# A change to a kernel

A Trainium2 kernel in raw Bass. Each change is traced through the code before it is run; then its result is given, and at the end why.

## The inputs

From the reference program:

~~~python
D_MODEL = 1024
BATCH = 1
SEQ = 256
DEPTH = 1
MEM_LEN = 256
EPS = 1e-5
NEG = -1e30
RET_HEADS = 4
RET_DK = 64
RET_DV = 128
RET_CHUNK = 128
MOBA_HEADS = 8
MOBA_HD = 64
MOBA_BLOCK = 256
MOBA_TOPK = 3
MOBA_QCHUNK = 32
MEM_HEADS = 4
MEM_HD = 128
N_BRANCH = 3
N_EXPERTS = 32
TOP_K = 4
D_FF = D_MODEL
SWIGLU_LIMIT = 7.0
SWIGLU_ALPHA = 1.702
MOE_BLOCK = 256
RET_Q = RET_HEADS * RET_DK
RET_V = RET_HEADS * RET_DV
MOBA_W = MOBA_HEADS * MOBA_HD
MEM_W = MEM_HEADS * MEM_HD
IN_SPLITS = (RET_Q, RET_Q, RET_V, RET_V, MOBA_W, MOBA_W, MOBA_W, MEM_W, N_BRANCH * D_MODEL)
D_IN = sum(IN_SPLITS)
SPLIT_POINTS = tuple(int(v) for v in np.cumsum(IN_SPLITS)[:-1])
kernel_name = "hybrid_retention_moba_memory_moe"
_drawn_inputs = setup_inputs
def setup_inputs(seed: int = 0) -> dict:
    key = jax.random.key(seed)
    ks = jax.random.split(key, 24)
    f32 = jnp.float32
    def nrm(k, shape, fan_in):
        return jax.random.normal(k, shape, f32) * (fan_in ** -0.5)
    def gain(k, shape):
        return 1.0 + 0.02 * jax.random.normal(k, shape, f32)
    L = DEPTH
    return {
        "x": jax.random.normal(ks[0], (BATCH, SEQ, D_MODEL), f32),
        "mem": jax.random.normal(ks[1], (BATCH, MEM_LEN, D_MODEL), f32),
        "g_mix": gain(ks[2], (L, D_MODEL)),
        "w_in": nrm(ks[3], (L, D_MODEL, D_IN), D_MODEL),
        "b_gate": 0.01 * jax.random.normal(ks[4], (L, N_BRANCH * D_MODEL), f32),
        "g_ret_out": gain(ks[5], (L, RET_DV)),
        "g_moba_q": gain(ks[6], (L, MOBA_HD)),
        "g_moba_k": gain(ks[7], (L, MOBA_HD)),
        "g_mem": gain(ks[8], (L, D_MODEL)),
        "w_mem_kv": nrm(ks[9], (L, D_MODEL, 2 * MEM_W), D_MODEL),
        "g_mem_q": gain(ks[10], (L, MEM_HD)),
        "g_mem_k": gain(ks[11], (L, MEM_HD)),
        "w_br_ret": nrm(ks[12], (L, RET_V, D_MODEL), RET_V),
        "w_br_moba": nrm(ks[13], (L, MOBA_W, D_MODEL), MOBA_W),
        "w_br_mem": nrm(ks[14], (L, MEM_W, D_MODEL), MEM_W),
        "w_out": nrm(ks[15], (L, D_MODEL, D_MODEL), D_MODEL),
        "g_ffn": gain(ks[16], (L, D_MODEL)),
        "w_router": nrm(ks[17], (L, D_MODEL, N_EXPERTS), D_MODEL),
        "b_router": 0.01 * jax.random.normal(ks[18], (L, N_EXPERTS), f32),
        "w_mlp1": nrm(ks[19], (L, N_EXPERTS, D_MODEL, 2 * D_FF), D_MODEL),
        "b_mlp1": 0.01 * jax.random.normal(ks[20], (L, N_EXPERTS, 2 * D_FF), f32),
        "w_mlp2": nrm(ks[21], (L, N_EXPERTS, D_FF, D_MODEL), D_FF),
        "b_mlp2": 0.01 * jax.random.normal(ks[22], (L, N_EXPERTS, D_MODEL), f32),
    }
def setup_inputs(seed=0):
    import zlib
    import numpy as np
    out = dict(_drawn_inputs(seed))
    spreads = {}
    factors = {'b_gate': 3.87,
     'g_moba_q': 11.473,
     'g_moba_k': 2.851,
     'g_mem': 4.56,
     'g_mem_q': 2.995,
     'g_mem_k': 2.812,
     'b_mlp1': 21.599,
     'b_mlp2': 24.789,
     'g_ret_out': 5.028,
     'b_router': 3.814,
     'g_ffn': 2.829}
    for name, (base, spread) in spreads.items():
        noise = np.random.default_rng([zlib.crc32(name.encode()), seed]).standard_normal(out[name].shape)
        drawn = base * np.exp(spread * noise) if base else spread * noise
        out[name] = __import__('jax').numpy.asarray(drawn.astype(out[name].dtype))
    for name, factor in factors.items():
        out[name] = (out[name] * factor).astype(out[name].dtype)
    return out
~~~

## The kernel

This version passes the check below. Parts that the changes do not touch are left out, as marked.

~~~python
import concourse.bass as bass
from concourse import mybir
from contextlib import ExitStack
F32 = mybir.dt.float32
F32R = mybir.dt.float32r
I32 = mybir.dt.int32
U32 = mybir.dt.uint32
ALU = mybir.AluOpType
ACT = mybir.ActivationFunctionType
AX = mybir.AxisListType
P = 128
S = 256
TT = S // P
D = 1024
KC = D // P
EPS = 1e-5
RET_H, RET_DK, RET_DV = 4, 64, 128
MOBA_H, MOBA_HD = 8, 64
MEM_H, MEM_HD = 4, 128
NE = 32
TOPK = 4
FF2 = 2 * D
LIMIT, ALPHA = 7.0, 1.702
SL = 64
MISC = 4 * P + 160
MAX_ITEMS = NE + (S * TOPK) // SL
G_COLS = 512
GROUPS = [("rqk", KC), ("mq", KC), ("mk", KC), ("cq", KC), ("ck", KC), ("rv", KC), ("cv", KC), ("mv", KC), ("rg", KC)]
GROUPS += [(f"gate{i}", KC) for i in range(6)]
BRANCH_ORDER = [(n, br) for n in range(2) for br in ("moba", "ret", "mem")]
GROUPS += [(f"br_{br}{n}", 4) for n, br in BRANCH_ORDER]
GROUPS += [(f"out{n}", KC) for n in range(2)]
GI = {name: i for i, (name, _) in enumerate(GROUPS)}
W_IN_COL = {"rqk": 0, "rv": 512, "rg": 1024, "mq": 1536, "mk": 2048, "mv": 2560, "cq": 3072,
            **{f"gate{i}": 3584 + 512 * i for i in range(6)}}
UNITS = [(g, hk) for g, (_, kc) in enumerate(GROUPS) for hk in range(kc // 4)]
N_MIX = len(UNITS)
UNITS_DONE = [sum(1 for (gg, _) in UNITS if gg <= g) for g in range(len(GROUPS))]
MIX_RING = 4
NATIVE_GROUPS = ("rqk",)
PIECES = ((0, 2), (2, 4), (4, 8))
PIECE_AT = [k0 for k0, _ in PIECES]
FIRST_W = (((0, 1, 0), (1, 2, 1)), ((2, 4, 2),), ())
SPLIT_UNITS = [m for m, (g, _) in enumerate(UNITS) if GROUPS[g][0] not in NATIVE_GROUPS]
MIX_HL = 2
SPLIT_3 = SPLIT_UNITS.index(UNITS_DONE[GI["gate5"]])
HI_SLOT = [k % MIX_HL if k < SPLIT_3 else (0, 2, 1)[(k - SPLIT_3) % 3] for k in range(len(SPLIT_UNITS))]
HI_LAST = [max([i for i in range(k) if HI_SLOT[i] == HI_SLOT[k]], default=None) for k in range(len(SPLIT_UNITS))]
assert N_MIX % MIX_RING == 0 and HI_SLOT[SPLIT_3 - 1] == MIX_HL - 1
W1U, W2U = 4, 2
IU = W1U + W2U
LOOPED = NE - 2
LOADS = [("up", 0, u) for u in range(W1U)]
for _j in range(1, LOOPED + 1):
    LOADS += [("up", _j, u) for u in range(W1U)] + [("down", _j - 1, v) for v in range(W2U)]
SLOTS_N = 8
LAST_BANK = {(0, 0): 4, (0, 1): 3, (1, 0): 7, (1, 1): 5}
SLOT = {load: n % SLOTS_N for n, load in enumerate(LOADS)}
USE = {load: n // SLOTS_N for n, load in enumerate(LOADS)}
LAST_DOWN = [(len(LOADS) + v) % SLOTS_N for v in range(W2U)]
assert not set(LAST_DOWN) & {SLOT[load] for load in LOADS[-IU:]}
Q_GROUPS = ["rqk", "mq", "mk", "cq", "ck"]
SCORE_COLS = [slice(0, P), slice(P, 384)]
RQK_BANKS = (0, 1, 4, 5)
HEADS = [("moba", h) for h in range(MOBA_H)] + [("mem", h) for h in range(MEM_H)]
NH = len(HEADS)
SLOTS = ["mv", "rg"] + [f"gate{i}" for i in range(6)]
def out_block(a):
    br, h = HEADS[a]
    return (br, h // 2) if br == "moba" else (br, h)
def schedule():
    def splits(g, which=(0, 1)):
        units = [m for m in SPLIT_UNITS if UNITS[m][0] == g]
        return [("split", m) for i, m in enumerate(units) if i in which]
    def tasks(*keys):
        return [("task",) + key for key in keys]
    tiles = range(TT)
    between = {"rqk": [],
               "mq": [],
               "mk": tasks(*[("qT", "mq", t) for t in tiles], ("ret_s", 0), ("ret_s", 1)),
               "cq": tasks(*[("qT", "mk", t) for t in tiles]),
               "ck": tasks(*[("qT", "cq", t) for t in tiles]),
               "rv": tasks(*[("qT", "ck", t) for t in tiles]),
               "cv": tasks(("ret_o", 0), ("ret_s", 2), ("ret_s", 3))}
    steps = []
    for g in ("rqk", "mq", "mk", "cq", "ck", "rv", "cv"):
        if g == "cv":
            steps += splits(GI[g] + 1, (0,)) + [("group", g)] + between[g] + splits(GI[g] + 1, (1,))
        else:
            steps += splits(GI[g] + 1) + [("group", g)] + between[g]
    for s, g in enumerate(SLOTS):
        last = g == SLOTS[-1]
        steps += splits(GI[g] + 1) + splits(GI[g] + 2) if last else splits(GI[g] + 1, (0,))
        if 0 < s <= NH // 2:
            steps += [("exp", 2 * s - 1), ("sums", 2 * s - 2), ("sums", 2 * s - 1)]
        steps += [("group", g)]
        if g == "mv":
            steps += tasks(("ret_o", 1))
        steps += tasks(*[("pv",) + key for key in dict.fromkeys(out_block(a) for a in (2 * s - 4, 2 * s - 3) if 0 <= a < NH)])
        steps += tasks(*[("pT", a) for a in (2 * s - 2, 2 * s - 1) if 0 <= a < NH])
        if g == "gate4":
            steps += [("silu",)]
        if not last:
            steps += splits(GI[g] + 1, (1,))
        if g == "gate4":
            steps += [("gates", (0, 1, 2))]
        if 2 * s < NH:
            steps += tasks(("sc", 2 * s), ("sc", 2 * s + 1)) + [("exp", 2 * s)]
        if g == "gate5":
            steps += tasks(*[("oT", "ret", t) for t in tiles])
    rest = SPLIT_UNITS[SPLIT_3 + 2:]
    for i, (n, br) in enumerate(BRANCH_ORDER):
        steps += [("split", rest.pop(0)), ("group", f"br_{br}{n}")]
        if i == 4:
            steps += tasks(*[("yT", 0, t) for t in tiles])
    steps += [("group", "out0")] + tasks(*[("yT", 1, t) for t in tiles]) + [("rest", "out0")]
    steps += [("split", rest.pop(0)), ("split", rest.pop(0)), ("half", "out0")]
    steps += [("group", "out1")] + tasks(*[("xT", t, 0) for t in tiles])
    steps += [("half", "out1")] + tasks(*[("xT", t, 1) for t in tiles]) + tasks(("pos",))
    assert not rest and sorted(s[1] for s in steps if s[0] == "split") == SPLIT_UNITS
    return steps
LATE = [("cnt",), ("off",), ("tabT",), ("tab",)] + [("b2", t, n) for t in range(TT) for n in range(2)]
END = IU
LATE_END = 3
LATE_PE = {(0, 0): LATE[1:3], (LATE_END, END): LATE[3:]}
LATE_DVE = {(LATE_END, END): LATE[3:]}
NORMS = ["x", "mem", "mq", "mk", "cq", "ck", "ret0", "ret1", "x2"]
SQUARES = [2, 2, 1, 1, 1, 1, 1, 1, 4]
SUMS = [0, 0, 1, 1, 1, 1, 1, 1, 1]
ROUTE = ["lg0", "lg1", "max0", "max1", "mi0", "mi1", "if", "oh0", "oh1", "m0", "m1", "nv", "rse", "w4", "ow0", "ow1",
         "g0", "g1", "g3", "n", "off", "offr", "s1", "s2", "s3", "t1", "t2", "u1", "u2", "u3", "si", "sz",
         "posi", "gi", "bsel", "it"]
PARTS = [s[1:] for s in schedule() if s[0] == "task" and s[1] in ("pv", "oT", "yT")]
RI = {n: i + 1 for i, n in enumerate(ROUTE)}
STEPS = schedule()
TASKS = {s[1:]: n for n, s in enumerate([s for s in STEPS if s[0] == "task"])}
N_TASKS = len(TASKS)
# ... lines 138 to 167 left out
def build(nc, a, out):
    ctx = ExitStack()
    with ctx:
        def sem(name):
            return ctx.enter_context(nc.semaphore(name))
        def sb(name, shape, dt=F32, scope=ctx):
            return scope.enter_context(nc.sbuf_tensor(name, shape, dt))
# ... lines 175 to 183 left out
        X = sb("X", [P, TT, D])
# ... lines 185 to 197 left out
        ident, before, ones, slotn = (misc[:, i * P:(i + 1) * P] for i in range(4))
# ... lines 199 to 226 left out
        MG = sb("MG", [P, TT, NE])
# ... lines 228 to 230 left out
        PG = sb("PG", [P, 2, TT, MAX_ITEMS])
# ... lines 232 to 243 left out
        V = {g: sb(f"V_{g}", [P, TT, 512], scope=mix) for g in ("rv", "cv", "mv", "rg")}
# ... lines 245 to 248 left out
        PT = [PTs[:, i * 512:(i + 1) * 512] for i in range(4)]
# ... lines 250 to 264 left out
        memT = gates[:, 0, D:3 * D].rearrange("p (k s) -> p k s", s=S)
# ... lines 266 to 274 left out
        XG = sb("XG", [P, KC, SL])
        AT = sb("AT", [P, KC, SL])
        Y = sb("Y", [P, 512])
        R = sb("R", [P, 512])
# ... lines 279 to 281 left out
        SG = sb("SG", [P, TT, SL])
        SS = sb("SS", [P, TT, 2 * SL])
        ST = sb("ST", [P, S])
        BL = sb("BL", [P, 4, SL], F32R)
        ends = sb("b2_and_alibi", [P, 2048 + 1536 - 128 - 4 * 256 + 128])
        SS2 = ends[:, 0:256].rearrange("p (t s) -> p t s", t=TT)
        STL = ends[:, 256:768]
        AT2 = ends[:, 768:1280].rearrange("p (k s) -> p k s", s=SL)
        Y2 = ends[:, 1280:1792]
# ... lines 291 to 293 left out
        PS = ctx.enter_context(nc.psum_tensor("PS", [P, 4096], F32))
        banks = [PS[:, i * 512:(i + 1) * 512] for i in range(8)]
        pair = [PS[:, i * 1024:(i + 1) * 1024].rearrange("p (t n) -> p t n", t=TT) for i in range(2)]
        def bank(key):
            return banks[4 + TASKS[key] % 4]
# ... lines 299 to 303 left out
        memT_in = sem("memT_in")
# ... lines 305 to 327 left out
        wh_done, wl_done = sem("wh_done"), sem("wl_done")
        hTh_done, hTl_done = sem("hTh_done"), sem("hTl_done")
        part_high = sem("part_high")
        bias_in = [sem(f"bias_in{i}") for i in range(2)]
# ... lines 332 to 334 left out
        zeroed = sem("zeroed")
        up_used, down_used = sem("up_used"), sem("down_used")
        sg_done = sem("sg_done")
        ss_mat = sem("ss_mat")
        st_pe, st_act = sem("st_pe"), sem("st_act")
        ga_pe, rows_act, xt_pe, xg = sem("ga_pe"), sem("rows_act"), sem("xt_pe"), sem("xg")
        swi = sem("swi")
        sgm = sem("sgm")
        tr_pe, at = sem("tr_pe"), sem("at")
        yc = sem("yc")
        sc_pe, sc_add = sem("sc_pe"), sem("sc_add")
        last_part = [sem(f"last_part{i}") for i in range(2)]
        end_act, end_dve = sem("end_act"), sem("end_dve")
        out_dma = sem("out_dma")
        N_CONST, N_BCAST = 1, 3
        gains_in, alibi_in = sem("gains_in"), sem("alibi_in")
        def sigmoid_gate(act, i):
            act.wait_ge(pair_sem(f"gate{i}"), GI[f"gate{i}"] // 2 + 1)
            act.activation(gates[:, :, 512 * i:512 * i + 512], gates[:, :, 512 * i:512 * i + 512], ACT.Sigmoid).then_inc(sig_done, 1)
        def mix_high_part(m):
            return mix_hi[HI_SLOT[SPLIT_UNITS.index(m)]]
        def in_sbuf(eng, key):
            n = TASKS[key]
            eng.wait_ge(bank_read[n % 4], n // 4 + 1)
        def late_in_sbuf(eng, key):
            n = LATE.index(key)
            eng.wait_ge(late_read[n % 2], n // 2 + 1)
        def late_bank(key):
            return banks[6 + LATE.index(key) % 2]
        def read_sem(key):
            return bank_read[TASKS[key] % 4]
        def pair_sem(g):
            return pair_free[GI[g] % 2]
        def weight_tile(kind, j, u):
            if isinstance(j, int):
                load = (kind, j, u)
                return ring[SLOT[load]], ring_in[SLOT[load]], 16 * (USE[load] + 1)
            load = (kind, LOOPED if kind == "up" else LOOPED - 1, u)
            return ring[SLOT[load]], ring_in[SLOT[load]], 16 * j + 16 * (USE[load] + 1 - load[1])
        def last_down_tile(v):
            n = len(LOADS) + v
            return ring[LAST_DOWN[v]], ring_in[LAST_DOWN[v]], 16 * (n // SLOTS_N + 1)
        def scatter_bank(t, n):
            return banks[(7, 3, 2, 6)[2 * t + n]]
        def number_of_items(eng):
            late_in_sbuf(eng, ("off",))
            return eng.value_load(items[0:1, MAX_ITEMS:MAX_ITEMS + 1], min_val=0, max_val=MAX_ITEMS - NE - 1) + NE
        def mixer_source(g, hk):
            name = GROUPS[g][0]
            if name in W_IN_COL:
                w, c = a["w_in"][0], W_IN_COL[name]
            elif name in ("ck", "cv"):
                w, c = a["w_mem_kv"][0], 512 * (name == "cv")
            elif name.startswith("br_"):
                w, c = a[{"ret": "w_br_ret", "moba": "w_br_moba", "mem": "w_br_mem"}[name[3:-1]]][0], 512 * int(name[-1])
            else:
                w, c = a["w_out"][0], 512 * int(name[-1])
            return w[512 * hk:512 * hk + 512, c:c + 512].rearrange("(k p) n -> p k n", p=P)
        block = ctx.enter_context(nc.Block())
        @block.sync
        def _(sp):
            for m, (g, hk) in enumerate(UNITS):
# ... lines 397 to 416 left out
                if m == 5:
                    sp.dma_start(memT, a["memT"]).then_inc(memT_in, 16)
            w1, w2 = a["w_mlp1"][0], a["w_mlp2"][0]
            def mixer_left(slot):
# ... lines 421 to 433 left out
            def slot_free(n):
                if n < SLOTS_N:
                    mixer_left(n)
                else:
                    kind, j, u = LOADS[n - SLOTS_N]
                    if kind == "up":
                        sp.wait_ge(up_used, W1U * j + u + 1)
                    else:
                        sp.wait_ge(down_used, W2U * j + u + 1)
            def load_w1(e, u, tile, landed):
                sp.dma_start(tile[:, :], w1[e, 2 * u * P:(2 * u + 2) * P, :].rearrange("e (p k) n -> p (e k n)", k=2)).then_inc(landed, 16)
            def load_w2(e, v, tile, landed):
                sp.dma_start(tile[:, :], w2[e, 4 * v * P:(4 * v + 4) * P, :].rearrange("e (p k) n -> p (e k n)", k=4)).then_inc(landed, 16)
# ... lines 447 to 453 left out
            def expert(j):
                return bass.ds(sp.value_load(items[0:1, bass.ds(j, 1)], min_val=0, max_val=NE - 1), 1)
            def load_item(j):
                e = expert(j)
                for u in range(W1U):
                    sp.wait_ge(up_used, W1U * (j - 1) + u + 1)
                    tile, landed, _ = weight_tile("up", j, u)
                    load_w1(e, u, tile, landed)
                e = expert(j - 1)
                for v in range(W2U):
                    sp.wait_ge(down_used, W2U * (j - 2) + v + 1)
                    tile, landed, _ = weight_tile("down", j - 1, v)
                    load_w2(e, v, tile, landed)
# ... lines 467 to 471 left out
            for v in range(W2U):
                kind, j, u = LOADS[len(LOADS) + v - SLOTS_N]
                sp.wait_ge(*((up_used, W1U * j + u + 1) if kind == "up" else (down_used, W2U * j + u + 1)))
                tile, landed, _ = last_down_tile(v)
                if v < W2U - 1:
                    load_w2(e, v, tile, landed)
                else:
                    for c, n, part_in in ((0, 2, landed), (2, 1, last_part[0]), (3, 1, last_part[1])):
                        rows = w2[e, 4 * v * P:(4 * v + 4) * P, :].rearrange("e (p k) n -> p (e k) n", k=4)
                        sp.dma_start(tile[:, c * D:(c + n) * D].rearrange("p (k n) -> p k n", k=n), rows[:, c:c + n, :]).then_inc(part_in, 16)
            for t in range(TT):
                sp.wait_ge(end_dve, t + 1)
# ... lines 484 to 487 left out
            def load_router(pool):
                pool.dma_start(gffn[:, :], a["g_ffn"][0:1, :].to_broadcast([P, D])).then_inc(bcast_in, 16)
                pool.dma_start(brt[:, :], a["b_router"][0:1, :].to_broadcast([P, NE])).then_inc(bcast_in, 16)
                pool.dma_start(wr[:, :, :], a["w_router"][0].rearrange("(k p) e -> p k e", p=P)).then_inc(bcast_in, 16)
            def normalised(h):
                if HEADS[h][0] == "moba":
                    pool.wait_ge(rcp_done, h + 1)
                else:
                    in_sbuf(pool, ("sc", h))
                for it in range(TT):
                    cols = SCORE_COLS[it] if HEADS[h][0] == "moba" else slice(it * S, (it + 1) * S)
                    ins = pool.tensor_scalar(probs[h % 4][:, cols], probs[h % 4][:, cols], smx[:, 3, 2 * h + it:2 * h + it + 1], None, ALU.mult)
                ins.then_inc(norm_done, 1)
# ... lines 501 to 522 left out
        def _(act):
            def roots(name, count, n):
                i = NORMS.index(name)
                act.wait_ge(sq_done, sum(SQUARES[:i + 1]))
                if SUMS[i]:
                    act.wait_ge(ss_done, sum(SUMS[:i + 1]))
                act.activation(stat[:, 1, 16 * i:16 * i + count], stat[:, 0, 16 * i:16 * i + count], ACT.Sqrt,
                               bias=eps, scale=1.0 / n).then_inc(sd_done, 1)
            def head_roots(name, heads, n):
                i, e = NORMS.index(name), TT * (name == "ck")
                act.wait_ge(sq_done, sum(SQUARES[:i + 1]))
                act.wait_ge(ss_done, sum(SUMS[:i + 1]))
                act.wait_ge(eps2_done, 1 + (name == "ck"))
                for t in range(TT):
                    cols = slice(16 * i + t * heads, 16 * i + (t + 1) * heads)
                    ins = act.activation(stat[:, 1, cols], stat[:, 0, cols], ACT.Sqrt, bias=eps2[:, e + t:e + t + 1], scale=1.0 / n)
                ins.then_inc(sd_done, 1)
            def row_squares(name, src):
                i = NORMS.index(name)
                for t in range(TT):
                    if sum(SQUARES[:i]) + t:
                        act.wait_ge(sq_done, sum(SQUARES[:i]) + t)
                    act.activation(sq, src[:, t, :], ACT.Square,
                                   accum_out=stat[:, 0, 16 * i + t:16 * i + t + 1]).then_inc(sq_done, 1)
                roots(name, TT, D)
            def load_table(func, column):
                act.activation(spare[:, column:column + 1], spare[:, 0:1], func)
            def mix_high(m):
                k = SPLIT_UNITS.index(m)
                act.wait_ge(raw_in[m % MIX_RING], 16 * (m // MIX_RING + (m % MIX_RING >= 2)))
                if HI_LAST[k] is not None:
                    act.wait_ge(unit_used, SPLIT_UNITS[HI_LAST[k]] + 1)
                elif k >= SPLIT_3:
                    act.wait_ge(silu_done, 2)
                    act.wait_ge(task_done, TASKS[("pv",) + out_block(MOBA_H - 1)] + 1)
                act.activation(mix_high_part(m)[:, :], raw[m % MIX_RING][:, :], ACT.Copy).then_inc(wh_done, 1)
            act.wait_ge(warm, 1)
            load_table(ACT.Sqrt, 1)
            act.wait_ge(hTf_done, len(PIECES))
            act.activation(hTh[:, :, :], hTf, ACT.Copy).then_inc(hTh_done, 1)
            for step in STEPS:
                if step[0] == "split":
# ... lines 565 to 592 left out
                elif step[0] == "group":
# ... lines 594 to 600 left out
                    if g == "mk":
                        act.wait_ge(hTf_done, len(PIECES) + 1)
                        act.activation(mTh[:, :, :], hTf, ACT.Copy).then_inc(hTh_done, 1)
                    if g in ("mq", "mk", "cq", "ck"):
                        act.wait_ge(unit_used, UNITS_DONE[GI[g]])
# ... lines 606 to 624 left out
                else:
# ... lines 626 to 633 left out
                    elif kind == "pT":
# ... lines 635 to 637 left out
                        if h >= 4:
                            act.wait_ge(task_done, TASKS[("pv",) + out_block(h - 4)] + 1)
                        act.activation(PT[h % 4][:, 0:n], b[:, 0:n], ACT.Copy).then_inc(read_sem(key), 1)
                    elif kind == "pv":
                        br, c = key[1:]
                        act.wait_ge(task_done, TASKS[key] + 1)
                        act.activation(oTp[br][0][:, c, :], b[:, 0:S], ACT.Copy).then_inc(part_high, 1)
                    elif kind == "oT":
                        br, t = key[1:]
# ... lines 647 to 649 left out
                    elif kind == "yT":
                        n, t = key[1:]
                        act.wait_ge(task_done, TASKS[key] + 1)
                        act.activation(hTh[:, 4 * n:4 * n + 4, t * P:(t + 1) * P], b.rearrange("p (c s) -> p c s", s=P),
                                       ACT.Copy).then_inc(part_high, 1)
                    elif kind == "xT":
                        t, kk = key[1:]
# ... lines 657 to 672 left out
                if step == ("group", "br_moba0"):
                    act.wait_ge(task_done, TASKS[("pv",) + out_block(NH - 1)] + 1)
                    for half in range(2):
                        act.dma_start(b1raw[32 * half:32 * half + 32, :], a["b_mlp1"][0]).then_inc(b1_in, 16)
                if step == ("group", "br_mem1"):
                    load_table(ACT.Sqrt, 1)
                    act.wait_ge(b1_in, 32)
                    act.activation(b1s[0:64, :], b1raw, ACT.Copy).then_inc(b1h, 1)
                for n, t in {("half", "out0"): [(0, 0), (0, 1)], ("group", "out1"): [(1, 0)], ("task", "xT", 0, 1): [(1, 1)]}.get(step, []):
                    act.wait_ge(x2_done, TT * n + t + 1)
# ... lines 683 to 685 left out
            def gathered_rows(i):
                act.wait_ge(ga_pe, i + 1)
                act.activation(R[:, :], banks[3], ACT.Copy).then_inc(rows_act, 1)
            def output_rows(i):
                act.wait_ge(down_used, W2U * (i + 1))
                act.activation(Y[:, :], banks[2], ACT.Copy).then_inc(yc, 1)
            def scatter_matrix(i):
                act.wait_ge(st_pe, i + 1)
                act.activation(ST[:, :], banks[6][:, 0:S], ACT.Copy).then_inc(st_act, 1)
            def activations(j):
                act.wait_ge(tr_pe, j + 1)
                act.activation(AT[:, :, :].rearrange("p (h c) s -> p h c s", h=2),
                               banks[5].rearrange("p (c h s) -> p h c s", h=2, s=SL), ACT.Copy).then_inc(at, 1)
            def body(j):
                later = not isinstance(j, int) or j >= 1
                act.wait_ge(swi, 4 * j + 1)
                act.activation(sig, glu, ACT.Sigmoid, scale=ALPHA).then_inc(sgm, 1)
                gathered_rows(j + 1)
                if later:
                    output_rows(j - 1)
                    scatter_matrix(j - 1)
                activations(j)
# ... lines 708 to 714 left out
            act.wait_ge(swi, 4 * j + 1)
            act.activation(sig, glu, ACT.Sigmoid, scale=ALPHA).then_inc(sgm, 1)
            act.wait_ge(st_pe, j)
            act.activation(STL, banks[6], ACT.Copy).then_inc(st_act, 1)
            act.wait_ge(tr_pe, j + 1)
            act.activation(AT2.rearrange("p (h c) s -> p h c s", h=2),
                           banks[1].rearrange("p (c h s) -> p h c s", h=2, s=SL), ACT.Copy).then_inc(at, 1)
            output_rows(j - 1)
            act.wait_ge(down_used, W2U * (j + 1))
            act.activation(Y2, banks[0], ACT.Copy).then_inc(yc, 1)
            for t in range(TT):
                act.wait_ge(sc_pe, 4 * (j - 1) + 2 * t + 1)
                act.activation(X[:, t, 0:512], banks[LAST_BANK[t, 0]], ACT.Copy).then_inc(end_act, 1)
            for t in range(TT):
                act.wait_ge(end_act, t + 1)
                act.dma_start(out[0, t * P:(t + 1) * P, 0:512], X[:, t, 0:512]).then_inc(out_dma, 16)
        @block.vector
        def _(dve):
            def linked(ins, s, value):
                ins.then_inc(s, 1)
                dve.wait_ge(s, value)
            def reciprocal_roots(name, count):
                i = NORMS.index(name)
                dve.wait_ge(sd_done, i + 1)
                linked(dve.reciprocal(stat[:, 2, 16 * i:16 * i + count], stat[:, 1, 16 * i:16 * i + count]), rs_done, i + 1)
                return stat[:, 2, 16 * i:16 * i + count]
            def row_roots(name):
                i = NORMS.index(name)
                reciprocal_roots(name, TT)
                sd = stat[:, 1, 16 * i:16 * i + TT]
                dve.scalar_tensor_tensor(eps2[:, TT * i:TT * (i + 1)], sd, EPS, sd, ALU.mult, ALU.mult).then_inc(eps2_done, 1)
            def with_gain(src, k0, k1, c):
                dve.tensor_tensor(hTf[:, k0:k1, :], src[:, k0:k1, :],
                                  gcol[:, c + k0:c + k1].rearrange("p (c o) -> p c o", o=1).to_broadcast([P, k1 - k0, S]),
                                  ALU.mult).then_inc(hTf_done, 1)
            rx2 = stat[:, 2, 16 * NORMS.index("x2"):16 * NORMS.index("x2") + TT]
            def gather_matrix(i):
                for t in range(TT):
                    dve.tensor_scalar(SG[:, t, :], slotn[:, 0:SL], posi[:, t, bass.ds(i, 1)], rx2[:, t:t + 1],
                                      ALU.is_equal, ALU.mult).then_inc(sg_done, 1)
                dve.tensor_scalar(BL[0:64, 0:4:3, :], ones[0:64, 0:2 * SL].rearrange("p (a s) -> p a s", a=2), bsel[:, bass.ds(i, 1)],
                                  None, ALU.mult).then_inc(sg_done, 1)
            def token_rows(t, n):
                half = slice(512 * n, 512 * n + 512)
                dve.wait_ge(x2_done, TT * n + t + 1)
                dve.wait_ge(task_done, TASKS[("yT", 1, TT - 1)] + 1)
                dve.tensor_tensor(hx[:, t, half], X[:, t, half], gffn[:, half], ALU.mult).then_inc(xt_done, 1)
            def mix_low(m):
                k = SPLIT_UNITS.index(m)
                dve.wait_ge(wh_done, k + 1)
                dve.tensor_tensor(rest[m % MIX_RING][:, :], raw[m % MIX_RING][:, :], mix_high_part(m)[:, :].bitcast(F32), ALU.subtract)\
                    .then_inc(wl_done, 1)
# ... lines 767 to 772 left out
            dve.wait_ge(hTh_done, 1)
            dve.tensor_tensor(hTl[:, :, :], hTf, hTh[:, :, :].bitcast(F32), ALU.subtract).then_inc(hTl_done, 1)
            for step in STEPS:
                if step[0] == "split":
# ... lines 777 to 780 left out
                if step[0] == "sums":
                    h = step[1]
                    cols = slice(2 * h, 2 * h + 2)
                    dve.wait_ge(exp_done, 2 * h + 2)
                    dve.reciprocal(smx[:, 3, cols], smx[:, 2, cols])\
                        .then_inc(rcp_done if HEADS[h][0] == "moba" else read_sem(("sc", h)), 1)
                    continue
                if step[0] == "silu":
# ... lines 789 to 792 left out
                if step[0] in ("group", "half"):
# ... lines 794 to 799 left out
                        row_roots("x")
                        dve.tensor_tensor(rx_sq[:, :], rx, rx, ALU.mult).then_inc(rx_sq_done, 1)
                        dve.wait_ge(unit_used, UNITS_DONE[GI[g]])
                        for c in (0, 2):
                            b = RQK_BANKS[c]
                            ins = dve.tensor_copy(qTs[g][:, c:c + 2, :],
                                                  PS[:, 512 * b:512 * b + 1024].rearrange("p (c n) -> p c n", c=2)[:, :, 0:S])
                        ins.then_inc(free, 1)
                    if g == "mq":
                        dve.wait_ge(hTl_done, 1)
                        dve.wait_ge(memT_in, 16)
                        with_gain(memT, 0, KC, KC)
                        row_roots("mem")
                    if g == "mk":
                        dve.wait_ge(hTh_done, 2)
                        dve.tensor_tensor(mTl[:, :, :], hTf, mTh[:, :, :].bitcast(F32), ALU.subtract).then_inc(hTl_done, 1)
                    if g in ("mq", "mk", "cq", "ck"):
                        i, hd = NORMS.index(g), (MOBA_HD if g[0] == "m" else MEM_HD)
                        heads = 512 // hd
                        dve.wait_ge(sq_done, sum(SQUARES[:i + 1]))
                        dve.tensor_reduce(stat[:, 0, 16 * i:16 * i + TT * heads], sq.rearrange("p (g d) -> p g d", d=hd),
                                          AX.X, ALU.add).then_inc(ss_done, 1)
                        r = reciprocal_roots(g, TT * heads)
                        q = Q_GROUPS.index(g)
                        if q >= 3:
                            dve.wait_ge(task_done, TASKS[("qT", Q_GROUPS[q - 2], 1)] + 1)
                        dve.tensor_tensor(tq[q % 2][:, :, :].rearrange("p t (h d) -> p (t h) d", d=hd),
                                          P2.rearrange("p t (h d) -> p (t h) d", d=hd),
                                          r.rearrange("p (g o) -> p g o", o=1).to_broadcast([P, TT * heads, hd]),
                                          ALU.mult).then_inc(free, 1)
                    elif g.startswith("gate"):
                        i = int(g[-1])
                        dve.wait_ge(bias_in[i % 2], 16 * (i // 2 + 1))
                        dve.wait_ge(unit_used, UNITS_DONE[GI[g]])
                        for t in range(TT):
                            ins = dve.scalar_tensor_tensor(gates[:, t, 512 * i:512 * i + 512], P2[:, t, :], rx[:, t:t + 1], bg[:, i % 2, :],
                                                           ALU.mult, ALU.add)
                            if t:
                                ins.then_inc(free, 1)
                    elif g.startswith("br_"):
                        n, br = int(g[-1]), g[3:-1]
                        gate = 2 * {"ret": 0, "moba": 1, "mem": 2}[br] + n
                        col = 512 * gate
                        half = slice(512 * n, 512 * n + 512)
                        dve.wait_ge(unit_used, UNITS_DONE[GI[g]])
                        dve.wait_ge(sig_done, gate + 2)
# ... lines 846 to 854 left out
                    elif g.startswith("out"):
                        n = int(g[-1])
                        half = slice(512 * n, 512 * n + 512)
                        rows = {("half", "out0"): [0, 1], ("group", "out1"): [0], ("half", "out1"): [1]}.get(step, [])
                        for t in rows:
# ... lines 860 to 882 left out
                elif kind == "ret_s":
                    h = key[1]
                    dve.wait_ge(task_done, TASKS[key] + 1)
                    if h == 0:
                        dve.wait_ge(table_in, 16)
                        dve.wait_ge(hTl_done, 2)
                    if h >= 2:
                        dve.wait_ge(task_done, TASKS[("ret_o", h // 2 - 1)] + 1)
# ... lines 891 to 1001 left out
            def scatter_matrix(i, matrix):
                for t in range(TT):
                    dve.tensor_scalar(matrix[:, t, :], slotn, posi[:, t, bass.ds(i, 1)], gi[:, t, bass.ds(i, 1)],
                                      ALU.is_equal, ALU.mult).then_inc(ss_mat, 1)
            def gathered(i):
                dve.wait_ge(xt_pe, i + 1)
                dve.tensor_copy(XG[:, :, :].rearrange("p (h c) s -> p h c s", h=2),
                                banks[4].rearrange("p (c h s) -> p h c s", h=2, s=SL)).then_inc(xg, 1)
            def add(i, q):
                t, n = q // 2, q % 2
                dve.wait_ge(sc_pe, 4 * i + (q + 1))
                dve.tensor_tensor(X[:, t, 512 * n:512 * n + 512], X[:, t, 512 * n:512 * n + 512], scatter_bank(t, n), ALU.add)\
                    .then_inc(sc_add, 1)
            def late_task(key):
# ... lines 1016 to 1026 left out
                elif kind == "off":
# ... lines 1028 to 1039 left out
                    linked(dve.scalar_tensor_tensor(selw[:, 1, NE:], sel[2], 3.0, selw[:, 1, NE:], ALU.mult, ALU.add), rout, RI["u2"])
                    dve.tensor_scalar(selw[:, 1, NE:], selw[:, 1, NE:], -float(SL), None, ALU.mult).then_inc(rout, 1)
                    dve.tensor_copy(selw[:, 0, 0:NE], ident[0:NE, 0:NE]).then_inc(rout, 1)
                    dve.memset(selw[:, 1, 0:NE], 0.0).then_inc(rout, 1)
# ... lines 1044 to 1068 left out
            def gated_unit(j):
                dve.wait_ge(up_used, W1U * (j + 1))
                dve.tensor_scalar(glu, PS[:, 0:1024:2], LIMIT, None, ALU.min).then_inc(swi, 1)
                dve.tensor_scalar(lin, PS[:, 1:1024:2], LIMIT, -LIMIT, ALU.min, ALU.max).then_inc(swi, 1)
                dve.wait_ge(swi, 4 * j + 2)
                dve.scalar_tensor_tensor(lin, lin, 1.0, glu, ALU.add, ALU.mult).then_inc(swi, 1)
                dve.wait_ge(swi, 4 * j + 3)
                dve.wait_ge(sgm, j + 1)
                dve.tensor_tensor(act_t, lin, sig, ALU.mult).then_inc(swi, 1)
# ... lines 1078 to 1085 left out
            with dve.Fori(LATE_END + 1, n_items - 1) as j:
                body(j)
            j = n_items - 1
            for q in range(4):
                add(j - 2, q)
            dve.wait_ge(up_used, W1U * j + 1)
            scatter_matrix(j - 1, SS)
            scatter_matrix(j, SS2)
            gated_unit(j)
            for t in range(TT):
                dve.wait_ge(sc_pe, 4 * (j - 1) + 2 * t + 2)
                dve.tensor_tensor(X[:, t, 512:D], X[:, t, 512:D], banks[LAST_BANK[t, 1]], ALU.add).then_inc(end_dve, 1)
        @block.tensor
        def _(pe):
            def keep_warm(count):
                for _ in range(count):
                    pe.transpose(pair[GI["out1"] % 2][:, 0, 0:P], ident, ident)
            pe.wait_ge(warm, 2)
            for _ in range(8):
                pe.matmul(banks[7][:, 0:P], warm_tile, warm_tile, start=True, stop=True)
            unit = 0
            for step in STEPS:
                if step[0] in ("split", "exp", "sums", "silu", "gates"):
                    continue
                if step[0] in ("group", "half", "rest"):
                    g = step[1]
                    gi_, kc = GI[g], dict(GROUPS)[g]
                    if g == "mq":
                        pe.wait_ge(hTl_done, 1)
                    if g == "ck":
                        pe.wait_ge(hTl_done, 2)
                    if g == "rqk":
                        for k in range(KC):
                            w = raw[k // 4][:, :].rearrange("p (k n) -> p k n", k=4)[:, k % 4, :]
                            if k in PIECE_AT:
# ... lines 1121 to 1172 left out
                def transposes(src, blocks=4):
                    for c in range(blocks):
                        mm = pe.transpose(b[:, c * P:(c + 1) * P], src(c), ident)
                    return mm
# ... lines 1177 to 1319 left out
            def gather(i):
                pe.wait_ge(sg_done, 3 * i + 2)
                for t in range(TT):
                    for n in range(2):
                        mm = pe.matmul(banks[3][n * SL:(n + 1) * SL, :], SG[:, t, :], hx[:, t, n * 512:(n + 1) * 512],
                                       start=(t == 0), stop=(t == 1))
                mm.then_inc(ga_pe, 1)
            def token_transposes(i):
                pe.wait_ge(rows_act, i + 1)
                for c in range(4):
                    mm = pe.transpose(banks[4][:, c * P:(c + 1) * P], R[:, 2 * P * (c // 2) + c % 2:2 * P * (c // 2 + 1):2], ident)
                mm.then_inc(xt_pe, 1)
            def biases(i, halves=(0, 1)):
                pe.wait_ge(sg_done, 3 * (i + 1))
                for n in halves:
                    pe.matmul(banks[n], BL[:, 0:2, :].rearrange("p a s -> p (a s)"), b1s[:, n * 512:(n + 1) * 512],
                              start=True, stop=False)
                    pe.matmul(banks[n], BL[:, 2:4, :].rearrange("p a s -> p (a s)"), b1s[:, D + n * 512:D + (n + 1) * 512],
                              start=False, stop=False)
            def up(j, u):
                tile, landed, count = weight_tile("up", j, u)
                pe.wait_ge(landed, count)
                for c in range(2):
                    for n in range(2):
                        for h in range(2):
                            cols = slice(c * FF2 + h * D + n * 512, c * FF2 + h * D + (n + 1) * 512)
                            mm = pe.matmul(PS[h * SL:(h + 1) * SL, n * 512:(n + 1) * 512], XG[:, 2 * u + c, :], tile[:, cols],
                                           start=False, stop=(u == W1U - 1 and c == 1))
                mm.then_inc(up_used, 1)
            def down_products(tile, parts, out, v, c):
                for n in range(2):
                    mm = pe.matmul(out[n * SL:(n + 1) * SL, :], parts[:, 4 * v + c, :],
                                   tile[:, c * D + n * 512:c * D + (n + 1) * 512],
                                   start=(v == 0 and c == 0), stop=(v == W2U - 1 and c == 3))
                return mm
            def down(j, v):
                tile, landed, count = weight_tile("down", j, v)
                pe.wait_ge(landed, count)
                for c in range(4):
                    mm = down_products(tile, AT, banks[2], v, c)
                mm.then_inc(down_used, 1)
            def scatter_transposes(i):
                pe.wait_ge(ss_mat, 2 * (i + 1))
                for t in range(TT):
                    mm = pe.transpose(banks[6][:, t * P:(t + 1) * P], SS[:, t, :], ident)
                mm.then_inc(st_pe, 1)
            def act_transposes(j, out):
                pe.wait_ge(swi, 4 * (j + 1))
                for c in range(4):
                    mm = pe.transpose(out[:, c * P:(c + 1) * P], act_t[:, c:512:4], ident)
                mm.then_inc(tr_pe, 1)
            def scatter(i):
                pe.wait_ge(yc, i + 1)
                pe.wait_ge(st_act, i + 1)
                for t in range(TT):
                    for n in range(2):
                        rows = slice(n * SL, (n + 1) * SL)
                        pe.matmul(scatter_bank(t, n), ST[rows, t * P:(t + 1) * P], Y[rows, :], start=True, stop=True).then_inc(sc_pe, 1)
            def body(j):
                looped = not isinstance(j, int) or j >= 2
# ... lines 1380 to 1423 left out
            for u in range(W1U):
# ... lines 1425 to 1428 left out
                if u in (1, 2):
                    t = u - 1
                    pe.matmul(banks[LAST_BANK[t, 0]], ident, X[:, t, 0:512], start=True, stop=False)
            pe.wait_ge(ss_mat, 2 * (j + 1))
            for i, matrix in enumerate((SS, SS2)):
                for t in range(TT):
                    mm = pe.transpose(banks[6][:, i * S + t * P:i * S + (t + 1) * P], matrix[:, t, :], ident)
            mm.then_inc(st_pe, 1)
            quarters = [(t, n) for t in range(TT) for n in range(2)]
            for v in range(W2U):
                if v == 1:
                    act_transposes(j, banks[1])
                down(j - 1, v)
            pe.wait_ge(at, j + 1)
            for v in range(W2U):
                tile, landed, count = last_down_tile(v)
                if v == 1:
                    pe.wait_ge(yc, j)
                    pe.wait_ge(st_act, j)
                    for t, n in quarters:
                        rows = slice(n * SL, (n + 1) * SL)
                        pe.matmul(banks[LAST_BANK[t, n]], STL[rows, t * P:(t + 1) * P], Y[rows, :], start=(n == 1), stop=False)
                pe.wait_ge(landed, count)
                for c in range(4):
                    if v == W2U - 1 and c >= 2:
                        pe.wait_ge(last_part[c - 2], 16)
                    mm = down_products(tile, AT2, banks[0], v, c)
                mm.then_inc(down_used, 1)
            pe.wait_ge(yc, j + 1)
            for t, n in quarters:
                rows = slice(n * SL, (n + 1) * SL)
                pe.matmul(banks[LAST_BANK[t, n]], STL[rows, S + t * P:S + (t + 1) * P], Y2[rows, :], start=False, stop=True)\
                    .then_inc(sc_pe, 1)
NAMES = ["x", "mem", "g_mix", "w_in", "b_gate", "g_ret_out", "g_moba_q", "g_moba_k", "g_mem", "w_mem_kv", "g_mem_q", "g_mem_k",
         "w_br_ret", "w_br_moba", "w_br_mem", "w_out", "g_ffn", "w_router", "b_router", "w_mlp1", "b_mlp1", "w_mlp2", "b_mlp2"]
def kernel(x, mem, g_mix, w_in, b_gate, g_ret_out, g_moba_q, g_moba_k, g_mem, w_mem_kv, g_mem_q, g_mem_k, w_br_ret, w_br_moba,
           w_br_mem, w_out, g_ffn, w_router, b_router, w_mlp1, b_mlp1, w_mlp2, b_mlp2):
    import numpy as np
    import concourse.bacc as bacc
# ... lines 1468 to 1470 left out
    arrays = {n: np.ascontiguousarray(v) for n, v in given.items()}
    cols = [arrays[n][0].reshape(KC, P).T for n in ("g_mix", "g_mem", "g_ffn")]
    cols += [np.tile(arrays[n][0], P // arrays[n].shape[1])[:, None] for n in ("g_moba_q", "g_moba_k", "g_mem_q", "g_mem_k", "g_ret_out")]
    arrays["gains"] = np.ascontiguousarray(np.concatenate(cols, 1))
    for n in ("g_mix", "g_mem", "g_moba_q", "g_moba_k", "g_mem_q", "g_mem_k", "g_ret_out"):
        del arrays[n]
    for n in ("x", "mem"):
        arrays[n + "T"] = np.ascontiguousarray(arrays[n][0].T.reshape(KC, P, S).transpose(1, 0, 2))
    arrays["decay"], arrays["alibi"], arrays["misc"] = host_constants()
    nc = bacc.Bacc("TRN2", target_bir_lowering=False, num_devices=1)
    aps = {n: nc.dram_tensor(f"in_{n}", v.shape, mybir.dt.from_np(v.dtype), kind="ExternalInput").ap() for n, v in arrays.items()}
    out = nc.dram_tensor("out", (1, S, D), F32, kind="ExternalOutput").ap()
# ... lines 1483 to 1486 left out
~~~

## The check

Each version is built for the chip and then run in the instruction-level simulator with its race detector on. The run must end, and the outputs must be finite and agree with the reference within bounds. A version can fail by a data race, a semaphore race, a deadlock, NaN or inf, wrong values, a read of memory that it has not written, or a refusal by the build. The simulator fills memory that was never written with NaN and refuses most reads of bytes that still belong to an earlier tile.

## Change 1, to the kernel above

~~~diff
--- before.py
+++ after.py
@@ -91,8 +91,6 @@
     for s, g in enumerate(SLOTS):
         last = g == SLOTS[-1]
         steps += splits(GI[g] + 1) + splits(GI[g] + 2) if last else splits(GI[g] + 1, (0,))
-        if 0 < s <= NH // 2:
-            steps += [("exp", 2 * s - 1), ("sums", 2 * s - 2), ("sums", 2 * s - 1)]
         steps += [("group", g)]
         if g == "mv":
             steps += tasks(("ret_o", 1))
@@ -105,7 +103,8 @@
         if g == "gate4":
             steps += [("gates", (0, 1, 2))]
         if 2 * s < NH:
-            steps += tasks(("sc", 2 * s), ("sc", 2 * s + 1)) + [("exp", 2 * s)]
+            steps += tasks(("sc", 2 * s), ("sc", 2 * s + 1))
+            steps += [("exp", 2 * s), ("exp", 2 * s + 1), ("sums", 2 * s), ("sums", 2 * s + 1)]
         if g == "gate5":
             steps += tasks(*[("oT", "ret", t) for t in tiles])
     rest = SPLIT_UNITS[SPLIT_3 + 2:]
@@ -344,6 +343,7 @@
         yc = sem("yc")
         sc_pe, sc_add = sem("sc_pe"), sem("sc_add")
         last_part = [sem(f"last_part{i}") for i in range(2)]
+        y2_right = sem("y2_right")
         end_act, end_dve = sem("end_act"), sem("end_dve")
         out_dma = sem("out_dma")
         N_CONST, N_BCAST = 1, 3
@@ -721,7 +721,7 @@
                            banks[1].rearrange("p (c h s) -> p h c s", h=2, s=SL), ACT.Copy).then_inc(at, 1)
             output_rows(j - 1)
             act.wait_ge(down_used, W2U * (j + 1))
-            act.activation(Y2, banks[0], ACT.Copy).then_inc(yc, 1)
+            act.activation(Y2[:, 0:256], banks[0][:, 0:256], ACT.Copy).then_inc(yc, 1)
             for t in range(TT):
                 act.wait_ge(sc_pe, 4 * (j - 1) + 2 * t + 1)
                 act.activation(X[:, t, 0:512], banks[LAST_BANK[t, 0]], ACT.Copy).then_inc(end_act, 1)
@@ -806,9 +806,6 @@
                                                   PS[:, 512 * b:512 * b + 1024].rearrange("p (c n) -> p c n", c=2)[:, :, 0:S])
                         ins.then_inc(free, 1)
                     if g == "mq":
-                        dve.wait_ge(hTl_done, 1)
-                        dve.wait_ge(memT_in, 16)
-                        with_gain(memT, 0, KC, KC)
                         row_roots("mem")
                     if g == "mk":
                         dve.wait_ge(hTh_done, 2)
@@ -827,6 +824,10 @@
                                           P2.rearrange("p t (h d) -> p (t h) d", d=hd),
                                           r.rearrange("p (g o) -> p g o", o=1).to_broadcast([P, TT * heads, hd]),
                                           ALU.mult).then_inc(free, 1)
+                        if g == "mq":
+                            dve.wait_ge(hTl_done, 1)
+                            dve.wait_ge(memT_in, 16)
+                            with_gain(memT, 0, KC, KC)
                     elif g.startswith("gate"):
                         i = int(g[-1])
                         dve.wait_ge(bias_in[i % 2], 16 * (i // 2 + 1))
@@ -1092,6 +1093,8 @@
             scatter_matrix(j - 1, SS)
             scatter_matrix(j, SS2)
             gated_unit(j)
+            dve.wait_ge(down_used, W2U * (j + 1))
+            dve.tensor_copy(Y2[:, 256:512], banks[0][:, 256:512]).then_inc(y2_right, 1)
             for t in range(TT):
                 dve.wait_ge(sc_pe, 4 * (j - 1) + 2 * t + 2)
                 dve.tensor_tensor(X[:, t, 512:D], X[:, t, 512:D], banks[LAST_BANK[t, 1]], ALU.add).then_inc(end_dve, 1)
@@ -1439,22 +1442,26 @@
                 if v == 1:
                     act_transposes(j, banks[1])
                 down(j - 1, v)
+            def scatter_last_but_one(quarters):
+                for t, n in quarters:
+                    rows = slice(n * SL, (n + 1) * SL)
+                    pe.matmul(banks[LAST_BANK[t, n]], STL[rows, t * P:(t + 1) * P], Y[rows, :], start=(n == 1), stop=False)
             pe.wait_ge(at, j + 1)
             for v in range(W2U):
                 tile, landed, count = last_down_tile(v)
-                if v == 1:
+                if v == 0:
                     pe.wait_ge(yc, j)
                     pe.wait_ge(st_act, j)
-                    for t, n in quarters:
-                        rows = slice(n * SL, (n + 1) * SL)
-                        pe.matmul(banks[LAST_BANK[t, n]], STL[rows, t * P:(t + 1) * P], Y[rows, :], start=(n == 1), stop=False)
+                    scatter_last_but_one(quarters[:2])
                 pe.wait_ge(landed, count)
                 for c in range(4):
                     if v == W2U - 1 and c >= 2:
                         pe.wait_ge(last_part[c - 2], 16)
                     mm = down_products(tile, AT2, banks[0], v, c)
                 mm.then_inc(down_used, 1)
+            scatter_last_but_one(quarters[2:])
             pe.wait_ge(yc, j + 1)
+            pe.wait_ge(y2_right, 1)
             for t, n in quarters:
                 rows = slice(n * SL, (n + 1) * SL)
                 pe.matmul(banks[LAST_BANK[t, n]], STL[rows, S + t * P:S + (t + 1) * P], Y2[rows, :], start=False, stop=True)\
~~~

### Trace

1. Hunks in order.
- H1: removes `("exp", 2s-1)`, `("sums", 2s-2)`, `("sums", 2s-1)` from before the group of slot s.
- H2: after `sc 2s`, `sc 2s+1` adds `exp 2s`, `exp 2s+1`, `sums 2s`, `sums 2s+1`. Touches `exp_done`, `rcp_done`, `bank_read`, `smx`, `probs`.
- H3: new semaphore `y2_right`.
- H4: ScalarE copies only `banks[0][:, 0:256]` to `Y2[:, 0:256]`, increments `yc`.
- H5: removes two waits and `with_gain(memT, 0, KC, KC)` from the head of VectorE's `mq` block.
- H6: puts them at the end of that block. Touches `hTf`, `hTf_done`, `hTl_done`, `memT_in`.
- H7: VectorE waits `down_used`, copies `banks[0][:, 256:512]` to `Y2[:, 256:512]`, increments `y2_right`.
- H8: the scatter of item j-1 is split into `quarters[:2]` before `v == 0` and `quarters[2:]` after the last down matmul; TensorE waits `y2_right`. Banks 4, 3, 7, 5.

2. H1 and H2 by hand. NH = 12, so `2 * s < NH` holds for s = 0..5.
- Old: `exp` even 0..10 at s = 0..5, `exp` odd 1..11 and `sums` 0..11 at s = 1..6.
- New: s = 0 gives exp 0, 1, sums 0, 1; s = 3 gives 6, 7; s = 5 gives 10, 11; s = 6, 7 give none.
- Each head still appears once and in ascending order. `dve.wait_ge(exp_done, 2 * h + 2)` runs from 2 to 24 as before.
- No `task` step moves, so `TASKS`, `bank(key)` and `n // 4 + 1` are unchanged.

3. What do the moved steps cross? Between the end of slot s and their old place in slot s+1 stands only `splits(GI[g] + 1, (0,))`. `last` is s = 7, where no exp or sums existed. So `exp 2s+1` and both `sums` now precede one `split`. Can this form a cycle? `sums` waits on `exp_done`, raised by ScalarE's exp steps, which now stand ahead of `mix_high` in ScalarE's queue. The exps follow the `sc` tasks of slot s, and TensorE skips `split`, `exp` and `sums` steps, so the `sc` tasks come before the group that needs that split. `mix_high` waits on `raw_in` and `unit_used` of earlier units. Nothing printed makes an exp depend on the later split. The exp body and the `sc` handlers are left out.

4. H5 and H6. The removed block carried `hTl_done >= 1` and `memT_in >= 16`; both return in H6 directly ahead of `with_gain`. Did `row_roots("mem")` lean on them? It reads `stat` behind `dve.wait_ge(sd_done, i + 1)`, which stays. `hTf_done` reaches `len(PIECES) + 1` = 4 later, at the end of `mq`. Its consumer is ScalarE at group `mk`: `act.wait_ge(hTf_done, len(PIECES) + 1)`. The VectorE `mq` block waits on `sq_done` and `sd_done` of norm `mq`, raised in ScalarE's `mq` steps, which precede `mk`. No cycle follows. The overwrite of `hTf` is still behind `hTl_done >= 1`, which itself followed `hTh_done >= 1`. Whether `hTf` or `memT` alias a buffer used in that block depends on definitions left out; `memT` lies in `gates`, which the gate groups write long after.

5. H4 and H7, counts. With j = n_items - 1, items 0..j each add W2U = 2 to `down_used`; for n_items = 34, j = 33, the final value is 68 = `W2U * (j + 1)`. The VectorE wait is reachable and equals the ScalarE wait. Both halves of `Y2` are written before TensorE reads `Y2[rows, :]`: left behind `yc >= j + 1`, right behind `y2_right >= 1`. Shapes are [128, 256] fp32 on both sides; PSUM to SBUF is legal for `tensor_copy`.

6. H7, neighbours on VectorE. Before it stands `gated_unit(j)`, whose last `swi` increment (4(j+1)) releases `act_transposes(j, banks[1])`, then `at`, then the last down matmuls, then `down_used` = 68. All that VectorE owes TensorE up to the last down matmuls is issued before the new wait. After it come the adds behind `sc_pe`, which TensorE raises after `y2_right`. The chain has no loop.

7. H4 against H7, the bank. Are the two reads of `banks[0]` ordered?
- ScalarE: `act.wait_ge(down_used, W2U * (j + 1))`, then `act.activation(Y2[:, 0:256], banks[0][:, 0:256], ACT.Copy)`.
- VectorE: `dve.wait_ge(down_used, W2U * (j + 1))`, then `dve.tensor_copy(Y2[:, 256:512], banks[0][:, 256:512])`.
- `banks[0]` is `PS[:, 0:512]`, one 2 KiB bank. Columns 0:256 are bytes 0..1023, columns 256:512 bytes 1024..2047, each over all 128 partitions, so all four quadrants.
- One increment, that of the last `down_products` matmul, releases both. VectorE does not wait on `yc`, ScalarE does not wait on `y2_right`.
The Trainium skill, "PSUM — Partial Sum Buffer", states that two different engines on one bank and quadrant at once raise `PSUM_COLLISION`, that a ScalarE read with a VectorE read counts, and that disjoint columns do not help. The two copies are an unordered pair on bank 0, on every schedule: a PSUM bank conflict.

8. H8, first half. At `v == 0` TensorE waits `yc >= j` and `st_act >= j`, the same waits as before, one trip earlier. `yc` = j comes from `output_rows(j - 1)` behind `down_used >= W2U * j`, raised by `down(j - 1, 1)` already issued. `st_act` = j precedes the `at` increment in ScalarE's queue. Both are reachable.

9. H8, flags. `quarters[:2]` = (0,0) bank 4 with start False, adding to the identity seed written at u = 1; (0,1) bank 3 with start True. `quarters[2:]` = (1,0) bank 7 with start False onto the seed of u = 2; (1,1) bank 5 with start True. The down group in between uses bank 0 only, so no start clears these bits. The same skill page states that matmuls start and complete in program order, so each bank gets seed, item j-1, item j in that order.

10. H8, earlier writes to banks 4 and 3. Bank 4 is already held by the seed. ScalarE last read bank 3 in `gathered_rows(j)`, whose `rows_act` TensorE awaits in `token_transposes`; VectorE's `add(j - 2, 1)` on bank 3 precedes `gated_unit(j)`, whose `swi` TensorE awaited in `act_transposes`. Row tiles: n = 0 and n = 1 go to different banks. `quarters[2:]` runs while bank 0 is read, but writes banks 7 and 5, and reads `Y` and `STL`, which are not rewritten afterwards. `sc_pe` increments are untouched.

11. Weighing. Steps 2 to 6 and 8 to 10 close on printed waits, with some handlers left out. Step 7 stands: two engines read bank 0 after the same semaphore value with nothing between them, certain in every run, at the tail of the kernel. The bytes are disjoint and both accesses are reads, so the check may let the pair go if it compares bytes only; the check names bank conflicts among its races. The forecast is a failure by that PSUM bank conflict.

Verdict before the run: it fails with a data race (chance of passing: 22 in 100).

### Result

The version failed with a data race.

~~~text
PsumBankConflict: PSUM bank conflict (core 0): Activation READ(PS) and the earlier DVE READ(PS) both use PSUM bank 0, partitions 0-31, and nothing orders them: the earlier instruction is DVE instruction #665 and engine Activation is only synchronized with DVE instructions through #664.
Prior Instruction I-1898 : DVE TensorCopy wait:S[down_used]>=R[DVE_tmp_1895] out=[dt.float32@b2_and_alibi_set+1536:[[2560, 128], [1, 256]]] in=[dt.float32@PS_set+256:[[4096, 128], [1, 256]]]  update:S[y2_right]++1
Current Instruction I-1140 : ACT Activation wait:S[down_used]>=R[Activation_tmp_1137] out=[dt.float32@b2_and_alibi_set+1280:[[2560, 128], [1, 256]]] in=[dt.float32@PS_set:[[4096, 128], [1, 256]], 0, 1, 0] func=ActivationFunctionType.Copy  update:S[yc]++1
~~~

## Trying a fix

Step 7 found it: DVE #665 is the `tensor_copy` of `banks[0][:, 256:512]`, I-1140 the ScalarE copy of columns 0:256, both released by `down_used`. A repair must order these two reads; a VectorE wait on `yc` does so and keeps both copies.

~~~diff
--- before.py
+++ after.py
@@ -1095,4 +1095,5 @@
             gated_unit(j)
             dve.wait_ge(down_used, W2U * (j + 1))
+            dve.wait_ge(yc, j + 1)
             dve.tensor_copy(Y2[:, 256:512], banks[0][:, 256:512]).then_inc(y2_right, 1)
             for t in range(TT):
~~~

The ScalarE copy into `Y2[:, 0:256]` is increment j + 1 of `yc`, after j from `output_rows`, so the VectorE read of bank 0 now follows it. ScalarE needs nothing from VectorE in between, so no cycle forms. The message sits at the kernel's tail, which suggests the moved mixer steps ran clean. What remains is a value error or a late fault around `quarters[2:]`; both look unlikely. Chance of passing: 92 in 100.

The patched version passed the check.

The run confirms that a `yc` wait orders the two reads of bank 0; it does not prove any other hunk alone, and the patched version was not run on a chip. The patch cures the fault and keeps the split copy, but gives up the overlap of its halves. The older `down_used` wait is now implied by `yc`. "A repair must order these two reads" is too strong: one engine reading the whole bank would do. The count of `j` earlier increments of `yc` rests partly on the left-out lines that call ScalarE's `body`.

## Why change 1 failed

The rule comes from the Trainium skill, "PSUM — Partial Sum Buffer": two engines may not use one bank and quadrant at once, even when both only read and the columns are disjoint.

Before the change ScalarE alone copied `banks[0]` into `Y2`. VectorE's last reads of bank 0, in `gated_unit(j)`, precede the `swi` increments that lead to `tr_pe >= j + 1`, for which ScalarE had already waited.

On a chip, overlapping reads raise `PSUM_COLLISION`, end with status 1004 and mostly return wrong data.

The trace in hindsight. Step 7 decided it. Two side remarks are false. Step 9 ends that each bank gets seed, item j-1, item j, but only banks 4 and 7 are seeded; banks 3 and 5 open with start True at item j-1, as the same step says. Step 11 says the check names bank conflicts among its races; the printed check names only data races and semaphore races. Neither remark carries the verdict.

The result settles step 11's doubt that the check "may let the pair go if it compares bytes only": disjoint columns did not spare the pair, nor did both being reads.

Steps 3 and 4 rested partly on left-out handlers and buffer definitions, and said so. Step 10's account of the last readers of bank 3 rested on left-out parts of `body`, which step 10 itself did not say; step 11 says only that some handlers are left out. The patched version keeps the schedule, `with_gain` and scatter changes, so together they pass the check. The trace named no second fault.

To carry over. When a PSUM evacuation is split between ScalarE and VectorE, work out the bank and quadrant of each half. A column split inside one 512-column fp32 bank needs semaphore waits that order the two reads, directly or through another engine, and a shared wait on the producer does not give that order. Halves in different banks, or in different quadrants of one bank, need no such order.
